# A change to a kernel

A Trainium2 kernel in Tile. Each change is traced through the code before it is run; then its result is given, and at the end why.

## The inputs

From the reference program:

~~~python
D_MODEL = 1024
BATCH = 1
SEQ = 512
DEPTH = 2
CHUNK = 64
HEAD_DIM = 64
GROUP_WIDTH = D_MODEL // 4
N_HEADS = GROUP_WIDTH // HEAD_DIM
ROPE_THETA = 10000.0
NEG_INF = -1e30
A_PREV_CHUNKS = 8
REL_CLIP = 128
MLA_NOPE_DIM = HEAD_DIM
MLA_ROPE_DIM = HEAD_DIM // 2
MLA_V_DIM = HEAD_DIM
MLA_Q_RANK = 192
MLA_KV_RANK = 128
Q_BLOCK = 128
SWA_WINDOW = 128
SWA_PREV_CHUNKS = SWA_WINDOW // CHUNK
SWA_KV_HEADS = 2
MEM_LEN = 256
MEM_HEADS = 4
SPLIT_WIDTHS = (
    GROUP_WIDTH, GROUP_WIDTH, GROUP_WIDTH, GROUP_WIDTH,
    MLA_Q_RANK, MLA_KV_RANK, MLA_ROPE_DIM, GROUP_WIDTH,
    GROUP_WIDTH, SWA_KV_HEADS * HEAD_DIM, SWA_KV_HEADS * HEAD_DIM, GROUP_WIDTH,
    GROUP_WIDTH, GROUP_WIDTH,
)
PROJ_WIDTH = sum(SPLIT_WIDTHS)
MIX_WIDTH = D_MODEL
FOURIER_WIDTH = MIX_WIDTH // 2
N_HEADS_2 = (MIX_WIDTH - FOURIER_WIDTH) // HEAD_DIM
N_KV_HEADS = 2
KV_GROUP = N_HEADS_2 // N_KV_HEADS
WINDOW = 128
BLOCK = 128
D_FF = 2816
CONV_WIDTH = 3
EPS = 1e-6
def setup_inputs(seed=0):
    out = dict(first_inputs(seed))
    for name, value in second_inputs(seed + 1).items():
        if name != "x":
            out[name + "_2"] = value
    return out
def setup_inputs(seed=0):
    import zlib
    import numpy as np
    out = dict(_drawn_inputs(seed))
    spreads = {}
    factors = {'rel_bias': 5.623,
     'mla_q_norm': 8.0,
     'w_uq': 2.736,
     'mla_kv_norm': 8.0,
     'swa_sinks': 8.0,
     'norm1_2': 3.302,
     'b_fourier_2': 3.193,
     'q_norm_2': 7.105,
     'k_norm_2': 7.786,
     'sink_2': 8.0,
     'g_fourier_out_2': 6.106,
     'g_attn_out_2': 5.27,
     'norm2_2': 5.481,
     'conv_b_2': 5.363}
    for name, (base, spread) in spreads.items():
        noise = np.random.default_rng([zlib.crc32(name.encode()), seed]).standard_normal(out[name].shape)
        drawn = base * np.exp(spread * noise) if base else spread * noise
        out[name] = __import__('jax').numpy.asarray(drawn.astype(out[name].dtype))
    for name, factor in factors.items():
        out[name] = (out[name] * factor).astype(out[name].dtype)
    return out
~~~

## The kernel

This version passes the check below. Parts that the changes do not touch are left out, as marked.

~~~python
import heapq
import math
from bisect import insort
from collections import deque
from contextlib import ExitStack
import numpy as np
import concourse.bass as bass
import concourse.tile as tile
from concourse import mybir
F32 = mybir.dt.float32
F32R = mybir.dt.float32r
I32 = mybir.dt.int32
AF = mybir.ActivationFunctionType
OP = mybir.AluOpType
AX = mybir.AxisListType
PSUM = bass.MemoryType.PSUM
D = 1024
S = 512
DEPTH = 2
MEM = 256
PROJ = 2912
FF = 2816
# ... lines 23 to 27 left out
C_B, C_BG = 1024, 1376
C_CQ, C_CKV, C_CG = 1632, 1888, 2144
C_MQ, C_MG = 2400, 2656
# ... lines 31 to 40 left out
    small = pieces(two_pi, (-9, -21, -33))
    return big, small
def _shape_constants():
    p = np.arange(128)[:, None]
    ident = np.eye(128)
# ... lines 46 to 52 left out
        return (np.arange(0, d, 2, dtype=np.float32) / np.float32(d)).astype(np.float64)
    freq = np.concatenate([10000.0 ** -exponents(64), 10000.0 ** -exponents(32)])
    freq = np.broadcast_to(freq, (128, 48))
    c1 = np.concatenate([ident, mask_a, mask_c, freq], axis=1).astype(np.float32)
# ... lines 57 to 67 left out
    dft = dft.astype(np.float32)
# ... lines 69 to 101 stand in the diff
        self.busy = [b for b in self.busy if b[1] > self.order.now - 20000]
        for b in self.busy:
            if b[0] - start >= ns:
                break
            start = max(start, b[1])
# ... lines 107 to 183 stand in the diff
            self.now = max(self.now, when)
            fn()
    def until(self, group):
        self.due()
        while self.open.get(group):
            self.wait()
            self.due()
    def due(self):
# ... lines 192 to 204 stand in the diff
                self.filled += self.now - was
                if not when:
                    return True
                item[1] = when
# ... lines 209 to 217 stand in the diff
        while self.heap:
            self.wait()
            self.due()
    def drain(self):
# ... lines 222 to 235 stand in the diff
            times = []
            if len(values) + len(turns) >= LOW and (n - len(units)) * fill > n * (self.filled - begin) and self.fill():
                continue
            for queue, tag in ((values, None), (turns, "t"), (units, "s")):
# ... lines 240 to 245 stand in the diff
                if queue is values:
                    queue.popleft()[1]()
                elif queue is turns:
                    _, turn, last = queue.popleft()
                    turn()
                    values.append((self.last + SLACK, last))
                else:
                    scores, turn, last = queue.popleft()
                    scores()
                    turns.append((self.last + SLACK, turn, last))
# ... lines 256 to 274 stand in the diff
    def f(ap):
        return ap.bitcast(F32)
# ... lines 277 to 288 stand in the diff
        mm(ps, a[1], b[0], False, stop)
    def pool_sub(dst, a, b):
        POOL.tensor_tensor(dst, a, b, OP.subtract)
    def split(dst, src, scale=None, pool=False):
# ... lines 293 to 305 left out
    with ExitStack() as top:
        cp = top.enter_context(tc.tile_pool(name="cp", bufs=1))
        xp = top.enter_context(tc.tile_pool(name="xp", bufs=1))
        wp = top.enter_context(tc.tile_pool(name="wp", bufs=1))
        sp = top.enter_context(tc.tile_pool(name="sp", bufs=40))
# ... lines 311 to 319 stand in the diff
            return g2(shape, F32R, "g2h"), g2(shape, F32R, "g2l")
# ... lines 321 to 331 stand in the diff
                load(dst, src)
            return raw
        def w_tiles(shape):
            return tuple(E.tile("w" + n, wp.tile(shape, F32R, name="w" + n, tag="w" + n, bufs=NW)) for n in ("hi", "lo"))
        def w_split(view, shape, kind=0):
            w = w_tiles(shape)
            dst = w
# ... lines 339 to 348 left out
        def cols(name, base, stride, c0, n, k0=0, nk=8):
            return dram(name, base + k0 * 128 * stride + c0, [[stride, 128], [128 * stride, nk], [1, n]])
        def w_cols(name, base, stride, c0, n, k0, nk):
            return w_raw(lambda r: [(r, cols(name, base, stride, c0, n, k0, nk))], [128, nk, n])
        def stat_half(raw, j, kind=1):
            return w_split(raw[:, :, 128 * j:128 * j + 128], [128, 8, 128], kind)
        def nat_steps(name, base, stride, c0, n, nk=8):
            ks, step = min(nk, 2048 // n // 2 * 2), max(1, 1024 // n)
            raws = [w_cols(name, base, stride, c0, n, k0, min(ks, nk - k0)) for k0 in range(0, min(nk, 2 * ks), ks)]
            yield
            for k0 in range(0, nk, ks):
                raw = raws.pop(0) if raws else w_cols(name, base, stride, c0, n, k0, min(ks, nk - k0))
                for k1 in range(0, min(ks, nk - k0), step):
                    m = min(step, nk - k0 - k1)
                    w = w_split(raw[:, k1:k1 + m], [128, m, n])
                    yield [cut(w, lambda a, k=k: a[:, k]) for k in range(m)]
        def nat_weights(*args):
            steps = nat_steps(*args)
            next(steps)
            return sum(steps, [])
        def g_stat(w, xt, evac, n=512, tag="g"):
# ... lines 370 to 375 left out
        def g_nat(ws, xt, n, evac, blocks=range(4), meanwhile=None):
# ... lines 377 to 387 left out
        XT = {}
        X = [None] * 4
        dp = top.enter_context(tc.tile_pool(name="dp", bufs=1, space=bass.MemoryType.DRAM))
        def rows(ap, t):
# ... lines 392 to 405 stand in the diff
            return cut(XT["x"], lambda a: a[:, kc])
        def xkt(kc, t):
            return cut(XT["x"], lambda a: a[:, kc, 128 * t:128 * t + 128])
# ... lines 409 to 420 left out
        def softmax(p, n, mn, src=None, sink=0):
# ... lines 422 to 431 left out
        def v_out(v, src, scale=None):
# ... lines 433 to 439 left out
        def join(y, o, r, scale):
            mine, other = slice(64 * r, 64 * r + 64), slice(64 - 64 * r, 128 - 64 * r)
            t = g2([128, 512], F32, "join")
            ACT.activation(t[mine], o[other], AF.Copy, scale=scale)
            DVE.scalar_tensor_tensor(y[mine], o[mine], scale, t[mine], OP.mult, OP.add)
        def bcast(dst, name, off, n):
            load2(dst, dram(name, off, [[0, 128], [1, n]]))
            return dst
        def first():
# ... lines 449 to 458 stand in the diff
                    DVE.tensor_scalar(dst, dst, MAGIC, None, OP.subtract)
# ... lines 460 to 515 left out
            def head_out(yt, p, r, o, sg, ys):
# ... lines 517 to 520 left out
                if r == 1:
                    while sg() is None or not E.ready(sg()[:, p]):
                        E.due()
                        E.wait()
# ... lines 525 to 597 left out
                                def values():
                                    if half == 0:
                                        o[0] = bank("o")
                                    for j in range(2):
                                        mm_values(o[0][:, 256 * half:256 * half + 256], vm[:, j, 2 * p + r],
                                                  cut(st["pt"], lambda a: a[:, j]), half == 0 and j == 0,
                                                  half == 1 and j == 1)
                                    if half == 1:
                                        head_out(yt, p, r, o[0], sg, ys)
# ... lines 607 to 609 left out
            def g_mem_kv(l, res):
                base = l * D * 512
                raw = [g4([128, 4, 256], F32, "mem") for _ in range(2)]
                mt = [g4p([128, 4, 256]) for _ in range(2)]
                rawk = w_raw(lambda r: [], [128, 8, 256])
# ... lines 615 to 635 stand in the diff
                    yield from g_stat(w, xk, lambda ps: evac(p, ps))
            def g_gates(l, c0, res, key, pairs=False):
                sg = res[key] = g4([128, 2, S], F32, "sg")
                yield from g_proj(l, c0, lambda p, ps: silu_gate(sg[:, p], ps), pairs)
            def g_half_gates(l, c0, res, key, p):
                if p == 0:
# ... lines 642 to 650 stand in the diff
            def g_av(l, res):
                va = res["va"] = [v_tile(2, 4) for _ in range(2)]
# ... lines 653 to 683 left out
            def g_b(l, res):
                gb = g2([128, 320], F32, "gb")
                bcast(gb[:, 0:192], "mla_q_norm", l * 192, 192)
# ... lines 687 to 694 stand in the diff
                    junk = g2([128, 192], F32, "junk")
                    ss = small(2)
                    ACT.activation(junk, ps[:, 0:192], AF.Square, scale=192.0 ** -0.5, accum_out=ss[:, 0:1])
                    ACT.activation(junk[:, 0:128], ps[:, 192:320], AF.Square, scale=128.0 ** -0.5,
                                   accum_out=ss[:, 1:2])
# ... lines 700 to 780 left out
                                def values():
                                    if b != 3:
                                        return
                                    o = bank("o")
                                    for j in (0, 2, 1, 3):
                                        m = 128 if j == 3 else 256
                                        mm_values(o[:, 128 * j:128 * j + m], vc[:, j, r],
                                                  cut(pts[0], lambda a: a[:, 2 * j:2 * j + m // 128].rearrange(
                                                      "p j q -> p (j q)")), j == 0, j == 3)
                                    head_out(yt, p, r, o, lambda: res.get("sgc"), ys)
# ... lines 791 to 793 left out
            def g_up(l, res):
# ... lines 795 to 811 left out
                for t in range(4):
# ... lines 813 to 826 left out
                    ACT.activation(nk[:, :, 0:64], pv[:, :, 0:64], AF.Identity, scale=rst[:, t, 1:2])
                    POOL.tensor_copy(nk[:, :, 64:96], kr[:, t:t + 1].to_broadcast([128, 4, 32]))
# ... lines 829 to 842 stand in the diff
                for _ in range(8):
                    E.fill()
# ... lines 845 to 851 left out
                E.attend(causal_units(lambda h, b: cut(qa, lambda a: rows64(a, h)[:, 128 * b:128 * b + 128]),
                                      lambda h, n: cut(ka, lambda a: rows64(a, h)[:, :n]),
# ... lines 854 to 860 stand in the diff
                E.drain()
                gains()
# ... lines 863 to 869 stand in the diff
                                      lambda h, n: cut(qk, lambda a: a[0:96, 4 + h, :n]),
                                      lambda j: vb[j // 2], lambda h, b: mask_a, lambda: res.get("sgb"), ytb), PACE[3])
                E.drain()
                ws = out_weights(l, [(ytc, [(0, 64, 512, 64), (64, 64, 640, 64)]), (ytb, [(0, 128, 256, 128)])])
                g = bcast(g4([128, D], F32, "lng"), "ln_gain", l * D, D)
# ... lines 875 to 881 stand in the diff
                    DVE.bn_aggr(mv, st6)
# ... lines 883 to 886 left out
                def outs():
                    for t in range(4):
# ... lines 889 to 912 stand in the diff
                if next(tables, 0) is None:
                    E.at(1500, table_step)
# ... lines 915 to 925 stand in the diff
            ss, junk = small(1), g4([128, D], F32, "h")
            ACT.activation(junk, X[t], AF.Square, scale=D ** -0.5, accum_out=ss)
            DVE.tensor_scalar(ss, ss, 1e-6, None, OP.add)
            rsqrt(ss, ss)
# ... lines 930 to 936 stand in the diff
                w = nh * 64
                sq, a, b = [g2([128, w], F32, "rot" + z) for z in "sab"]
# ... lines 939 to 951 left out
                def finish():
# ... lines 953 to 958 left out
                    DVE.tensor_tensor(zr, za, zs, OP.mult)
# ... lines 960 to 970 stand in the diff
                        turn128(tp[:, 128 * k:128 * k + 128], ro[:, 128 * k:128 * k + 128], ident)
# ... lines 972 to 1036 left out
            def g_fourier(l, res):
# ... lines 1038 to 1070 left out
                gf = small()
                load2(gf, dram("g_fourier_out_2", l * 512, [[1, 128], [128, 4]]))
# ... lines 1073 to 1078 stand in the diff
                        mm3(pv[:, 0:256], cut(wmi, lambda a: a[:, b, cs]), cut(q, lambda a: a[:, b]),
                            start=b == 0, stop=b == 1)
# ... lines 1081 to 1098 left out
            def squares(acc, c, y):
                if c == 0:
                    ACT.activation(acc, y, AF.Square)
                else:
                    sq = g2([128, 512], F32, "sq")
                    ACT.activation(sq, y, AF.Square)
                    POOL.tensor_tensor(acc, acc, sq, OP.add)
# ... lines 1106 to 1112 stand in the diff
                return r
            def window_units(l, res):
                qt, kt, v = res["qt"], res["kt"], res["v"]
# ... lines 1116 to 1200 left out
            def g_wo_f(l, res):
                load_x()
                ws = wo_weights(l, [(0, 128, 0, 128)])
                rstd = []
                for t in range(4):
# ... lines 1206 to 1212 stand in the diff
                y = g2([128, 512], F32, "cv")
                ACT.activation(y, ps, AF.Identity, bias=cw[:, 3, c:c + 1], scale=cw[:, 1, c:c + 1])
# ... lines 1215 to 1289 left out
                def outs():
                    rstd = []
                    for t in range(4):
                        yield from g_wo(ws, lambda k: cut(res["ya"][k // 2], lambda a: a[:, k % 2]), rstd, t,
                                        lambda: rstd.append(token_rstd(res["sqa"])))
                        turn = rms_to_xt(t, g)
                        def late(t=t, turn=turn):
                            turn()
                            if t % 2:
                                E.add(first_tiles(t // 2))
                        E.then(late, "t")
# ... lines 1301 to 1320 left out
                    st["steps"] = nat_steps("w_in_2", l * D * IN2, IN2, 512, 512)
# ... lines 1322 to 1332 left out
        layer1, res2 = first()
        layer2, rope_gains, q_evac = second()
        st = [{}, {}]
        layer1(1, res2, lambda: None, next_input(0, st[0], 1), lambda: rope_gains(0, st[0]))
        layer2(0, st[0], next_input(1, st[1], 3), lambda: rope_gains(1, st[1]))
# ... lines 1338 to 1344 stand in the diff
          'w_down_2']
# ... lines 1346 to 1356 left out
def kernel(**inputs):
# ... lines 1358 to 1360 left out
    arrays = _arrays(inputs)
    aps = {n: nc.dram_tensor(n, a.shape, mybir.dt.from_np(a.dtype), kind="ExternalInput").ap()
# ... lines 1363 to 1368 stand in the diff
~~~

## The check

Each version is built for the chip and then run in the instruction-level simulator with its race detector on. The run must end, and the outputs must be finite and agree with the reference within bounds. A version can fail by a data race, a semaphore race, a deadlock, NaN or inf, wrong values, a read of memory that it has not written, or a refusal by the build. The simulator fills memory that was never written with NaN and refuses most reads of bytes that still belong to an earlier tile. Tile gives a tile its slot at its first write; tiles of one tag take their slots in the order in which the code first writes them, while other ready work may be reordered; a deadlock over slots is found when the kernel is built.

## Change 1, to the kernel above

~~~diff
--- before.py
+++ after.py
@@ -69,33 +69,44 @@
     return c1, c2, dft
 SLACK = 300
 PIECE = 512
+ROOM = 6
 ROPE_AT = 20000
 WINDOW = 5
 LOW = 2
-PACE = [40e3, 0e3, 0e3, 0e3, 45e3]
+PACE = [0e3, 35e3, 40e3, 0e3, 45e3]
 POOL_EACH = (0, 0, 0, 0)
 NORM = (0, 1)
 BANKS = dict(g=3, s=2, t=2, o=1)
 NW, NRAW = 5, 2
-PLACES = dict(BANKS, whi=NW, wlo=NW, raw=NRAW)
-SEM = 230
-LOG = []
-MODEL = []
+NB4, NB2 = 20, 17
+PLACES = dict(BANKS, whi=NW, wlo=NW, raw=NRAW, g4=NB4, g2=NB2, small=40, st6=4, xd=2)
+LAT = dict(TT=0, TA=197, TD=196, TG=222, TQ=222, AT=281, AA=153, AD=152, AG=170, AQ=170, DT=256, DA=128, DD=127, DG=155,
+           DQ=155, GT=309, GA=77, GD=60, GG=102, GQ=102, QT=0, QA=0, QD=0, QG=0, QQ=0)
 class Engine:
-    def __init__(self, engine, order, fixed, each, rates=None):
-        self.engine, self.order, self.fixed, self.each, self.rates, self.busy = engine, order, fixed, each, rates or {}, []
+    def __init__(self, engine, order, kind):
+        self.engine, self.order, self.kind, self.busy = engine, order, kind, []
+    def cost(self, name, n, psum, few, power):
+        if self.kind == "A":
+            return 0.8342 * n + (51 if psum else 93) + 93 * few
+        if self.kind == "D":
+            few -= name == "tensor_tensor_reduce"
+            fast = name in ("tensor_scalar", "tensor_copy") and not psum
+            return 69 + (0.521 if fast else 1.0417) * n + 61 * few * (n > 1)
+        if power:
+            return 300 + 164 * n
+        return {"memset": 42 + 0.82 * n, "tensor_copy": 120 + 3.33 * n}.get(name, 150 + 2.1 * n)
     def __getattr__(self, name):
         op = getattr(self.engine, name)
         def call(*args, **kw):
             aps = [a for a in (*args, *kw.values()) if hasattr(a, "shape")]
-            n = max(math.prod(a.shape[1:]) for a in aps)
+            sizes = [math.prod(a.shape[1:]) for a in aps]
+            n = max(sizes)
             writes, reads = aps[:1], aps[1:]
             if name == "tensor_tensor_reduce" or "accum_out" in kw:
                 writes.append(reads.pop())
-            self.order.issue(self, self.fixed + self.rates.get(name, self.each) * n, writes, reads)
-            r = op(*args, **kw)
-            MODEL.append((r.ins.name, self.order.last - SEM))
-            return r
+            psum = any(self.order.tags.get(a.name) in BANKS for a in reads)
+            ns = self.cost(name, n, psum, sizes.count(1) if n > 1 else 0, OP.pow in args)
+            self.order.issue(self, ns, writes, reads, lambda: op(*args, **kw))
         return call
     def place(self, start, ns):
         start = max(start, self.order.now - 20000)
@@ -107,77 +118,126 @@
         insort(self.busy, (start, start + ns))
         return start + ns
 class Order:
-    def __init__(self):
+    def __init__(self, tc, uses):
+        self.tc, self.pins = tc, set()
+        self.filled = 0.0
+        self.uses, self.counts, self.keys, self.ctx, self.gone = uses, {}, {}, [(), 0], set()
         self.now, self.last, self.seq, self.heap, self.q = 0.0, 0.0, 0, [], deque()
-        self.seen, self.free, self.rings = {}, {}, {tag: deque([None] * n) for tag, n in PLACES.items()}
-        self.open, self.dma, self.count = {}, 0.0, [0] * 8
+        self.seen, self.free, self.rings = {}, {}, {}
+        self.open, self.dma, self.count, self.ops, self.tags = {}, 0.0, [0] * 8, [], {}
     def tile(self, tag, ap):
-        if tag in self.rings:
-            self.free[ap.name] = self.bank(tag)
-            self.gone.add(self.rings[tag].popleft())
-            self.rings[tag].append(ap.name)
+        key = self.key()
+        self.tags[ap.name], self.keys[ap.name] = tag, key
+        if self.uses is not None:
+            ring = self.rings.setdefault(tag, [])
+            if len(ring) < PLACES.get(tag, 1):
+                ring.append(ap.name)
+            else:
+                assert any(map(self.dead, ring)), "no place for " + tag
+                old = min((n for n in ring if self.dead(n)), key=self.end)
+                self.free[ap.name] = self.end(old)
+                self.gone.add(old)
+                ring[ring.index(old)] = ap.name
         return ap
+    def room(self, tag):
+        ring = self.rings.get(tag, [])
+        return PLACES[tag] - len(ring) + (sum(map(self.dead, ring)) if self.uses is not None else 0)
+    def rooms(self, tag, n):
+        while self.room(tag) < n:
+            yield self.now + 200
+    def key(self):
+        self.ctx[1] += 1
+        return self.ctx[0] + (self.ctx[1],)
+    def dead(self, name):
+        return self.counts.get(self.keys[name], 0) == self.uses.get(self.keys[name], 0)
+    def end(self, name):
+        return max(self.free.get(name, 0.0), max((t for times in self.seen.get(name, {}).values()
+                                                  for t in times.values()), default=0.0))
+    def within(self, ctx, fn):
+        was, self.ctx = self.ctx, ctx
+        try:
+            return fn()
+        finally:
+            self.ctx = was
     def bank(self, tag):
-        boxes = self.seen.get(self.rings[tag][0], {})
-        return max((t for times in boxes.values() for t in times), default=0.0)
+        ring = self.rings.get(tag, [])
+        if self.uses is None or len(ring) < PLACES[tag]:
+            return 0.0
+        return min((self.end(n) for n in ring if self.dead(n)), default=self.now + 200)
     def box(self, ap):
         (row, rows), *dims = ap.ap
         p, lo = divmod(ap.offset, row)
         steps = [s * (n - 1) for s, n in dims]
         return p, p + rows, lo + sum(s for s in steps if s < 0), lo + sum(s for s in steps if s > 0) + 1
-    def ready(self, *aps, write=False):
+    def ready(self, *aps, write=False, by="T"):
         when = 0.0
         for ap in aps:
-            if write:
-                when = max(when, self.free.get(ap.name, 0.0))
+            if write and self.free.get(ap.name):
+                when = max(when, self.free[ap.name] + 200)
             p0, p1, lo, hi = self.box(ap)
-            for (q0, q1, l, h), (wrote, read) in self.seen.get(ap.name, {}).items():
+            for (q0, q1, l, h), times in self.seen.get(ap.name, {}).items():
                 if q0 < p1 and p0 < q1 and l < hi and lo < h:
-                    when = max(when, wrote, read if write else 0.0)
+                    for (read, e), t in times.items():
+                        if write or not read:
+                            when = max(when, t + LAT[e + by])
         return when
-    gone = set()
-    filled = 0.0
-    def done(self, end, writes, reads):
+    def done(self, end, writes, reads, by):
         for a in (*writes, *reads):
             assert a.name not in self.gone, a.name
-        for k, aps in enumerate((writes, reads)):
+            if a.name in self.keys:
+                k = self.keys[a.name]
+                self.counts[k] = self.counts.get(k, 0) + 1
+        for read, aps in enumerate((writes, reads)):
             for ap in aps:
-                times = self.seen.setdefault(ap.name, {}).setdefault(self.box(ap), [0.0, 0.0])
-                times[k] = max(times[k], end)
-    def issue(self, engine, ns, writes, reads):
-        start = max(self.ready(*reads), self.ready(*writes, write=True))
-        self.last = engine.place(start, ns) + SEM
-        self.done(self.last, writes, reads)
-    def product(self, ns, out, start, *ins):
+                times = self.seen.setdefault(ap.name, {}).setdefault(self.box(ap), {})
+                times[read, by] = max(times.get((read, by), 0.0), end)
+    def emit(self, start, end, fn, aps):
+        self.ops.append((start, len(self.ops), end, fn, [a.name for a in aps]))
+    def flush(self):
+        self.ops.sort(key=lambda op: op[:2])
+        for start, k, end, fn, _ in self.ops:
+            r = fn()
+            if k in self.pins:
+                self.tc.keep_in_program_order(r)
+    def issue(self, engine, ns, writes, reads, fn):
+        start = max(self.ready(*reads, by=engine.kind), self.ready(*writes, write=True, by=engine.kind))
+        end = engine.place(start, ns)
+        self.last = end + LAT[engine.kind + "T"]
+        self.done(end, writes, reads, engine.kind)
+        self.emit(end - ns, end, fn, (*writes, *reads))
+    def product(self, fn, ns, out, start, *ins):
         when = self.ready(*ins)
         if start:
             when = max(when, self.ready(out, write=True))
-        if when > self.now + 50:
-            LOG.append((self.now, when - self.now))
         self.now = max(self.now, when) + ns
-        self.last = self.now + SEM
-        self.done(self.last, [out], ins)
-    def load(self, dst, src):
-        name = getattr(src, "name", None)
-        start = max(self.dma, self.ready(dst, write=True), self.ready(src) if name in self.seen else 0.0)
-        self.dma = start + math.prod(dst.shape) * 4 / 360
-        self.done(self.dma + 2000, [dst], [])
-        if name in self.seen:
-            self.done(self.dma + 2000, [], [src])
+        self.last = self.now
+        self.done(self.now, [out], ins, "T")
+        self.emit(self.now - ns, self.now, fn, (out, *ins))
+    def load(self, dst, src, fn, engine=None):
+        dsts, srcs = [[a] if a.name in self.tags else [] for a in (dst, src)]
+        start = max(self.dma, self.now - 20000, self.ready(*srcs, by="Q"), self.ready(*dsts, write=True, by="Q"))
+        if engine:
+            start = engine.place(start, 1040) - 1040
+        self.emit(start, start, fn, dsts + srcs)
+        self.dma = max(self.dma, start + 1100) + math.prod(dst.shape) * 4 / 360
+        end = max(start, self.dma) + 950
+        self.done(end, dsts, srcs, "Q")
     def push(self, when, fn):
         self.seq += 1
         heapq.heappush(self.heap, (when, self.seq, fn))
     def at(self, delay, fn):
-        self.push(self.now + delay, fn)
+        ctx = [self.key(), 0]
+        self.push(self.now + delay, lambda: self.within(ctx, fn))
     def then(self, fn, tag=None, group=None, on=()):
         def ready():
             if tag and self.bank(tag) > self.now:
-                self.push(self.bank(tag), ready)
+                self.push(self.bank(tag), lambda: self.within(ctx, ready))
             else:
                 fn()
                 self.open[group] -= 1
         self.open[group] = self.open.get(group, 0) + 1
-        self.push((self.ready(*on) if on else self.last) + SLACK, ready)
+        ctx = [self.key(), 0]
+        self.push((self.ready(*on) if on else self.last) + SLACK, lambda: self.within(ctx, ready))
     def force(self, group):
         while self.open.get(group):
             when, _, fn = heapq.heappop(self.heap)
@@ -192,13 +252,13 @@
         while self.heap and self.heap[0][0] <= self.now:
             heapq.heappop(self.heap)[2]()
     def add(self, *gens):
-        self.q.extend([gen, 0.0] for gen in gens)
+        self.q.extend([gen, 0.0, [self.key(), 0]] for gen in gens)
     def fill(self):
         for item in list(self.q)[:1]:
             while item[1] <= self.now:
                 was = self.now
                 try:
-                    when = next(item[0])
+                    when = self.within(item[2], lambda: next(item[0]))
                 except StopIteration:
                     self.q.remove(item)
                     break
@@ -209,9 +269,8 @@
         return False
     def wait(self, until=None):
         if not self.fill():
-            times = [t for _, t in list(self.q)[:1]] + [h[0] for h in self.heap[:1]] + ([until] if until else [])
+            times = [t for _, t, _ in list(self.q)[:1]] + [h[0] for h in self.heap[:1]] + ([until] if until else [])
             if times:
-                LOG.append((self.now, max(0, min(times) - self.now)))
                 self.now = max(self.now, min(times))
     def settle(self):
         self.due()
@@ -222,14 +281,21 @@
         while self.q:
             self.due()
             self.wait()
-    def run(self, gen):
+    def run(self, gen, fill=False):
         for when in gen:
             self.due()
             while when and when > self.now:
+                if fill:
+                    self.wait(when)
+                    self.due()
+                    continue
                 self.now = min([when] + [h[0] for h in self.heap[:1]])
                 self.due()
     def attend(self, units, fill=0.0):
-        units, turns, values = deque(units), deque(), deque()
+        def own(unit):
+            ctx = [self.key(), 0]
+            return [lambda fn=fn: self.within(ctx, fn) for fn in unit]
+        units, turns, values = deque(own(unit) for unit in units), deque(), deque()
         n, begin = len(units), self.filled
         while units or turns or values:
             self.due()
@@ -240,6 +306,8 @@
                 if not queue or queue is units and len(turns) + len(values) >= WINDOW:
                     continue
                 when = max(0 if queue is units else queue[0][0], self.bank(tag) if tag else 0)
+                if queue is units and self.room("g2") < ROOM or queue is turns and values and self.room("g4") < 2:
+                    when = self.now + 200
                 if when > self.now:
                     times.append(when)
                     continue
@@ -256,19 +324,23 @@
                 break
             else:
                 self.wait(min(times))
-def two_blocks(tc, i, out):
+def plan(arrays):
+    import concourse.bacc as bacc
+    nc = bacc.Bacc("TRN2", target_bir_lowering=False, num_devices=1)
+    aps = {n: nc.dram_tensor(n, a.shape, mybir.dt.from_np(a.dtype), kind="ExternalInput").ap()
+           for n, a in arrays.items()}
+    out = nc.dram_tensor("out_0_dram", (1, S, D), F32, kind="ExternalOutput").ap()
+    with tile.TileContext(nc) as tc:
+        return two_blocks(tc, aps, out)
+def two_blocks(tc, i, out, uses=None):
     nc = tc.nc
-    E = Order()
+    E = Order(tc, uses)
     PE = nc.tensor
-    ACT = Engine(nc.scalar, E, 50, 0.84)
-    DVE = Engine(nc.vector, E, 60, 1.05, {"tensor_scalar": 0.53, "tensor_copy": 0.53, "tensor_tensor_reduce": 0.43})
-    POOL = Engine(nc.gpsimd, E, 150, 2.1, {"memset": 1.0})
+    ACT, DVE, POOL = Engine(nc.scalar, E, "A"), Engine(nc.vector, E, "D"), Engine(nc.gpsimd, E, "G")
     def load(dst, src):
-        E.load(dst, src)
-        nc.sync.dma_start(dst, src)
+        E.load(dst, src, lambda: nc.sync.dma_start(dst, src))
     def load2(dst, src):
-        E.load(dst, src)
-        nc.gpsimd.dma_start(dst, src)
+        E.load(dst, src, lambda: nc.gpsimd.dma_start(dst, src), POOL)
     def dram(name, off, ap):
         t = i[name]
         return bass.AP(tensor=t.tensor, offset=t.offset + off, ap=ap)
@@ -277,12 +349,10 @@
     def cut(pair, fn):
         return fn(pair[0]), fn(pair[1])
     def mm(ps, a, b, start=True, stop=True):
-        E.product(max(256, ps.shape[1]) / 2.4 + 0.4, ps, start, a, b)
-        r = PE.matmul(ps, a, b, start=start, stop=stop)
-        MODEL.append((r.ins.name, E.now))
+        E.product(lambda: PE.matmul(ps, a, b, start=start, stop=stop), max(256, ps.shape[1]) / 2.4 + 2.4,
+                  ps, start, a, b)
     def turn128(dst, src, identity):
-        PE.transpose(dst, src, identity)
-        E.product(107, dst, True, src)
+        E.product(lambda: PE.transpose(dst, src, identity), 109, dst, True, src, identity)
     def mm3(ps, a, b, start=False, stop=False):
         mm(ps, a[0], b[0], start, False)
         mm(ps, a[0], b[1], False, False)
@@ -311,9 +381,9 @@
         pp = top.enter_context(tc.tile_pool(name="pp", bufs=1, space=PSUM))
         bp = top.enter_context(tc.tile_pool(name="bp", bufs=1))
         def g4(shape, dt, name="g4"):
-            return bp.tile(shape, dt, name=name, tag="g4", bufs=NB4)
+            return E.tile("g4", bp.tile(shape, dt, name=name, tag="g4", bufs=NB4))
         def g2(shape, dt, name="g2"):
-            return bp.tile(shape, dt, name=name, tag="g2", bufs=NB2)
+            return E.tile("g2", bp.tile(shape, dt, name=name, tag="g2", bufs=NB2))
         def g4p(shape):
             return g4(shape, F32R, "g4h"), g4(shape, F32R, "g4l")
         def g2p(shape):
@@ -321,11 +391,10 @@
         def bank(tag="g"):
             return E.tile(tag, pp.tile([128, 512], F32, name="bank_" + tag, tag=tag, bufs=BANKS[tag]))
         def small(n=4):
-            return sp.tile([128, n], F32, name="small", tag="small")
-        ident = cp.tile([128, 128], F32, name="ident")
-        mhalf = cp.tile([128, 10], F32, name="mhalf")
+            return E.tile("small", sp.tile([128, n], F32, name="small", tag="small"))
+        ident = E.tile("ident", cp.tile([128, 128], F32, name="ident"))
+        mhalf = E.tile("mhalf", cp.tile([128, 10], F32, name="mhalf"))
         POOL.memset(mhalf, -0.5)
-        load2(ident, dram("c1", 0, [[944, 128], [1, 128]]))
         def w_raw(pieces, shape):
             raw = E.tile("raw", wp.tile(shape, F32, name="raw", tag="raw", bufs=NRAW))
             for dst, src in pieces(raw):
@@ -392,14 +461,14 @@
             return bass.AP(tensor=ap.tensor, offset=ap.offset + t * 128 * D, ap=[[D, 128], [1, D]])
         def store_x(t):
             if t == 0:
-                XT["d"] = dp.tile([S, D], F32, name="xd", tag="xd", bufs=2)
+                XT["d"] = E.tile("xd", dp.tile([S, D], F32, name="xd", tag="xd", bufs=2))
             load(XT["d"][128 * t:128 * t + 128], X[t])
         def load_x(src=None):
             for t in range(4):
                 X[t] = g4([128, D], F32, "x")
                 load(X[t], XT["d"][128 * t:128 * t + 128] if src is None else rows(src, t))
         def xt_tiles():
-            return tuple(xp.tile([128, 8, S], F32R, name="xt" + n, tag="xt" + n) for n in "hl")
+            return tuple(E.tile("xt" + n, xp.tile([128, 8, S], F32R, name="xt" + n, tag="xt" + n)) for n in "hl")
         def new_xt():
             XT["x"] = xt_tiles()
         def xk(kc):
@@ -449,10 +518,11 @@
             cc = g4([128, 816], F32, "c1")
             mask_a, mask_c, freq = cc[:, 0:512], cc[:, 512:768], cc[:, 768:816]
             rope = g4([128, 4, 192], F32, "rope")
-            pos_i = bp.tile([128, 4], I32, name="pos_i")
+            pos_i = E.tile("pos_i", bp.tile([128, 4], I32, name="pos_i"))
             def rope_tables():
                 pos = small()
                 DVE.tensor_copy(pos, pos_i)
+                E.pins.add(len(E.ops) - 1)
                 ang, n1, n2, n3, tmp = [g2([128, 192], F32, "trig") for _ in range(5)]
                 def rne(dst, src, inv):
                     DVE.tensor_scalar(dst, src, inv, MAGIC, OP.mult, OP.add)
@@ -615,21 +685,26 @@
                 for h in range(2):
                     load(raw[h], cols("mem_t", 0, 256, 0, 256, 4 * h, 4))
                     load(rawk[:, 4 * h:4 * h + 4], cols("w_mem_kv", base, 512, 0, 256, 4 * h, 4))
+                steps = nat_steps("w_mem_kv", base, 512, 256, 256)
+                next(steps)
                 for h in range(2):
                     split(mt[h], raw[h])
                 yield
                 km = g2p([128, 2, 256])
                 for p in range(2):
+                    yield from E.rooms("whi", 1)
                     yield from g_stat(stat_half(rawk, p), lambda kc: cut(mt[kc // 4], lambda a: a[:, kc % 4]),
                                       lambda ps: split(cut(km, lambda a: a[:, p]), ps[:, :256]), n=256)
                 vm = v_tile(2, 4)
-                ws = nat_weights("w_mem_kv", base, 512, 256, 256)
+                yield from E.rooms("whi", 2)
+                ws = sum(steps, [])
                 yield from g_nat(ws, lambda k, b: cut(mt[k // 4], lambda a: a[:, k % 4, 128 * b:128 * b + 128]), 256,
                                  lambda b, ps: v_out(vm[:, b], ps.rearrange("p (h e) -> p h e", h=4)),
                                  range(2))
                 res["km"], res["vm"] = km, vm
-            def g_proj(l, c0, evac, pairs=False):
-                raw = w_cols("w_in", l * D * PROJ, PROJ, c0, 256, 0, 8)
+            def g_proj(l, c0, evac, pairs=False, raw=None):
+                if raw is None:
+                    raw = w_cols("w_in", l * D * PROJ, PROJ, c0, 256, 0, 8)
                 v = raw.rearrange("p k (s t e) -> p k t s e", s=2, t=2)
                 for p in range(2):
                     w = w_split(v[:, :, p], [128, 8, 128], 1) if pairs else stat_half(raw, p)
@@ -642,9 +717,9 @@
                     res[key] = g4([128, 2, S], F32, "sg")
                 raw = w_cols("w_in", l * D * PROJ, PROJ, c0 + 128 * p, 128, 0, 8)
                 yield from g_stat(stat_half(raw, 0), xk, lambda ps: silu_gate(res[key][:, p], ps))
-            def g_qk(l, c0, scale, res, key):
+            def g_qk(l, c0, scale, res, key, raw=None):
                 q = res[key] = g4p([128, 2, S])
-                yield from g_proj(l, c0, lambda p, ps: split(cut(q, lambda a: a[:, p]), ps, scale))
+                yield from g_proj(l, c0, lambda p, ps: split(cut(q, lambda a: a[:, p]), ps, scale), raw=raw)
             def g_proj_nat(l, c0, n, evac):
                 ws = nat_weights("w_in", l * D * PROJ, PROJ, c0, n)
                 yield from g_nat(ws, xkt, n, evac)
@@ -687,8 +762,8 @@
                 bcast(gb[:, 192:320], "mla_kv_norm", l * 128, 128)
                 ct = res["ct"] = g4p([128, 2, S])
                 kvt = res["kvt"] = g2p([128, S])
-                kr = res["kr"] = bp.tile([128, 4, 32], F32, name="kr", tag="kr", bufs=1)
-                rst = res["rst"] = bp.tile([128, 4, 2], F32, name="rst", tag="rst", bufs=1)
+                kr = res["kr"] = E.tile("kr", bp.tile([128, 4, 32], F32, name="kr", tag="kr", bufs=1))
+                rst = res["rst"] = E.tile("rst", bp.tile([128, 4, 2], F32, name="rst", tag="rst", bufs=1))
                 def evac(t, ps):
                     nat = g2([128, 384], F32, "nat")
                     DVE.tensor_tensor(nat[:, 0:320], ps[:, 0:320], gb, OP.mult)
@@ -829,14 +904,14 @@
                     E.then(lambda src=nk, q=q: late(src, 4, q), "t")
                     v_out(vb[t // 2][:, t % 2], pv[:, :, 64:128], rst[:, t, 1:2])
                     yield
-            def layer1(l, res, boundary, nxt, gains):
+            def layer1(l, res, boundary, nxt, gains, raw=None):
                 nb = {}
                 def bias(h, b):
                     if b == 0 and h < 3:
                         nb[h + 1] = bias_tile(l, h + 1)
                     return nb[h]
                 nb[0] = bias_tile(l, 0)
-                E.run(g_qk(l, C_MQ, -0.125, res, "qm"))
+                E.run(g_qk(l, C_MQ, -0.125, res, "qm", raw))
                 ytm = g4p([128, 2, S])
                 E.add(g_gates(l, C_MG, res, "sgm"), g_qk(l, C_AQ, -0.125, res, "qa"),
                       g_qk(l, C_AK, 1.0, res, "ka"), g_av(l, res))
@@ -854,7 +929,7 @@
                                       lambda j: va[j // 2], bias, lambda: res.get("sga"), yta), PACE[1])
                 E.drain()
                 E.add(g_gates(l, C_CG, res, "sgc", True), g_b(l, res), g_half_gates(l, C_BG, res, "sgb", 0),
-                      g_up(l, res))
+                      g_half_gates(l, C_BG, res, "sgb", 1), g_up(l, res))
                 E.until("c")
                 ytc = g4p([128, 2, S])
                 E.attend(sink_units(l, res, ytc), PACE[2])
@@ -863,7 +938,7 @@
                 ytb = g4p([128, 2, S])
                 load_x(i["x"] if l == 0 else None)
                 ws = out_weights(l, [(ytm, [(0, 128, 768, 128)]), (yta, [(0, 128, 0, 128)])])
-                E.add(g_half_gates(l, C_BG, res, "sgb", 1), *[g_out(ws, t, True) for t in range(4)])
+                E.add(*[g_out(ws, t, True) for t in range(4)])
                 E.settle()
                 qk, vb = res["qk"], res["vb"]
                 E.attend(causal_units(lambda h, b: cut(qk, lambda a: a[0:96, h, 128 * b:128 * b + 128]),
@@ -875,7 +950,7 @@
                 bb = bcast(g4([128, D], F32, "lnb"), "ln_bias", l * D, D)
                 new_xt()
                 def norm(t):
-                    st6 = sp.tile([128, 2, 6], F32, name="st6", tag="st6", bufs=4)
+                    st6 = E.tile("st6", sp.tile([128, 2, 6], F32, name="st6", tag="st6", bufs=4))
                     mv, r = small(2), small(1)
                     for h in range(2):
                         DVE.bn_stats(st6[:, h], X[t][:, 512 * h:512 * h + 512])
@@ -889,24 +964,30 @@
                         yield from g_out(ws, t, False)
                         norm(t)
                         nxt(t)
-                E.run(outs())
                 boundary()
+                E.run(outs(), l == 0)
                 E.settle()
-            load2(cc, dram("c1", 128, [[944, 128], [1, 816]]))
-            load2(pos_i, dram("positions", 0, [[1, 128], [128, 4]]))
             res = {}
             kv = g_mem_kv(0, res)
             next(kv)
             new_xt()
-            raws = []
-            for h in range(4):
-                raws.append(g4([128, 2, S], F32, "x_t"))
-                load(raws[h], cols("x_t", 0, S, 0, S, 2 * h, 2))
+            def get_x(h):
+                raw = g4([128, 2, S], F32, "x_t")
+                load(raw, cols("x_t", 0, S, 0, S, 2 * h, 2))
+                split(cut(XT["x"], lambda a: a[:, 2 * h:2 * h + 2]), raw)
             E.add(kv)
-            for h in range(4):
-                for _ in range(8):
-                    E.fill()
-                split(cut(XT["x"], lambda a: a[:, 2 * h:2 * h + 2]), raws[h])
+            get_x(0)
+            get_x(1)
+            while E.room("raw") < 1:
+                E.wait()
+            halves = [cols("w_in", 0, PROJ, C_MQ + 128 * p, 128) for p in range(2)]
+            raw = w_raw(lambda r: [(r[:, :, 0:128], halves[0])], [128, 8, 256])
+            get_x(2)
+            get_x(3)
+            load(raw[:, :, 128:256], halves[1])
+            load(ident, dram("c1", 0, [[944, 128], [1, 128]]))
+            load(cc, dram("c1", 128, [[944, 128], [1, 816]]))
+            load(pos_i, dram("positions", 0, [[1, 128], [128, 4]]))
             E.drain()
             tables = rope_tables()
             def table_step():
@@ -915,11 +996,13 @@
             E.at(ROPE_AT, table_step)
             res2 = {}
             def between():
-                E.add(g_mem_kv(1, res2))
+                kv = g_mem_kv(1, res2)
+                next(kv)
+                E.add(kv)
             def go(t):
                 store_x(t)
                 E.then(lambda: to_xt(t, X[t]), "t")
-            layer1(0, res, between, go, lambda: None)
+            layer1(0, res, between, go, lambda: None, raw)
             E.drain()
             return layer1, res2
         def rms_to_xt(t, gain):
@@ -930,7 +1013,7 @@
             DVE.scalar_tensor_tensor(junk, X[t], ss, gain, OP.mult, OP.mult)
             return lambda: to_xt(t, junk)
         def second():
-            ones = cp.tile([128, 1], F32, name="ones")
+            ones = E.tile("ones", cp.tile([128, 1], F32, name="ones"))
             POOL.memset(ones, 1.0)
             const = {}
             def heads(t, nat, nh, tab, turn):
@@ -960,11 +1043,11 @@
                     E.then(lambda: turn(sq), "t")
                 E.then(finish)
             def q_evac(l, res, t, ps):
+                if "qt" not in res:
+                    res["qt"] = E.within([("qt", l), 0], lambda: [g4p([128, 2, S]) for _ in range(2)])
                 nat = g2([128, 512], F32, "natq")
                 ACT.activation(nat, ps, AF.Copy)
                 def q_turn(ro):
-                    if "qt" not in res:
-                        res["qt"] = [g4p([128, 2, S]) for _ in range(2)]
                     q = slice(128 * t, 128 * t + 128)
                     tp = bank("t")
                     for k in range(4):
@@ -1073,6 +1156,7 @@
                 sqs = res["sqf"] = g2([128, 512], F32, "sqf")
                 yield E.ready(*wmi, *wpl, *p, *q, *ny)
                 for c in range(4):
+                    yield from E.rooms("g2", 4)
                     cs = slice(128 * c, 128 * c + 128)
                     pv = bank()
                     for b in range(2):
@@ -1106,7 +1190,7 @@
             def token_rstd(acc):
                 ps = bank()
                 for t in range(4):
-                    PE.matmul(ps[:, t:t + 1], acc[:, 128 * t:128 * t + 128], ones, start=True, stop=True)
+                    mm(ps[:, t:t + 1], acc[:, 128 * t:128 * t + 128], ones)
                 r = small()
                 DVE.tensor_scalar(r, ps[:, 0:4], 1.0 / 512, 1e-6, OP.mult, OP.add)
                 rsqrt(r, r)
@@ -1206,7 +1290,7 @@
                     yield from g_wo(ws, lambda k: cut(res["yf"], lambda a: a[:, k]), rstd, t,
                                     lambda: rstd.append(token_rstd(res["sqf"])))
             def conv_weights(l):
-                cw = bp.tile([128, 4, 44], F32, name="cw", tag="cw", bufs=1)
+                cw = E.tile("cw", bp.tile([128, 4, 44], F32, name="cw", tag="cw", bufs=1))
                 load2(cw, dram("conv", l * 128 * 176, [[176, 128], [44, 4], [1, 44]]))
                 return cw
             def conv(ps, cw, c):
@@ -1338,7 +1422,9 @@
         E.settle()
         E.drain()
         layer2(1, st[1], lambda t: load(rows(out, t), X[t]), lambda: None)
-NB4, NB2 = 20, 17
+        if uses is not None:
+            E.flush()
+    return E.counts
 _NAMES = ['x', 'mem', 'positions', 'w_in', 'mla_q_norm', 'w_uq', 'mla_kv_norm', 'w_ukv', 'swa_sinks', 'w_mem_kv',
           'w_out', 'ln_gain', 'ln_bias', 'norm1_2', 'w_in_2', 'w_fourier_2', 'b_fourier_2', 'q_norm_2', 'k_norm_2',
           'sink_2', 'g_fourier_out_2', 'g_attn_out_2', 'w_o_2', 'norm2_2', 'w_up_2', 'conv_w_2', 'conv_b_2',
@@ -1363,6 +1449,6 @@
            for n, a in arrays.items()}
     out = nc.dram_tensor("out_0_dram", (1, S, D), F32, kind="ExternalOutput").ap()
     with tile.TileContext(nc) as tc:
-        two_blocks(tc, aps, out)
+        two_blocks(tc, aps, out, plan(arrays))
     r = run_bass_kernel_spmd(nc, [arrays], core_ids=[0])
     return r.results[0]["out_0_dram"]
~~~

### Trace

1. The hunks, in order.
- Constants: `ROOM`, a new `PACE`, `NB4, NB2 = 20, 17` moved up, a wider `PLACES`, and a table `LAT`. `SEM`, `LOG` and `MODEL` go.
- `Engine`: a `kind` and a `cost`; the instruction becomes a lambda passed to `issue`.
- `Order`: rings for all tags, `keys`, `counts`, contexts, `emit`, `flush`, `pins`; `product` and `load` take a function.
- `run` gets `fill`; `attend` gets contexts and room tests on g2 and g4.
- `plan` is a dry run that returns counts. The real run gets them as `uses`.
- g4, g2, small, ident, mhalf, xd, xt, pos_i, kr, rst, st6, ones and cw pass through `E.tile`.
- `g_mem_kv` prefetches its value weights; `g_proj`/`g_qk` accept `raw`; half gate 1 moves before `g_up`; `boundary()` moves before `outs()`.
- The start: `get_x`, split `raw` loads, and ident, cc and pos_i on sync.
- `qt` is allocated in its own context; `token_rstd` uses `mm`; `g_fourier` waits for g2 rooms; `E.flush()` ends the build.

2. Does sorting break data order? `flush` sorts by `(start, index)`. A reader has start at least `t + LAT[e+by]`, where t is the writer's end. Costs are positive, so the writer's start is below its end even for `TT=0`. The subtraction `self.now - ns` can lose a rounding bit, while the nearest dependent PE starts are over 100 ns apart. A writer after a reader uses `write or not read`, which includes the reads. RAW, WAR and WAW on tracked tiles keep their call order.

3. `LAT` needs 25 keys, from T, A, D, G and Q on each side. The rows TT..TQ, AT..AQ, DT..DQ, GT..GQ and QT..QQ are all there. The keys `times[read, by]` match the unpacking `(read, e)`. No KeyError.

4. PE order. `product` omits `ready(out)` when start is False. `now` only rises: in `run` it is set to the minimum of `when` and a heap head that `due` has left above `now`. Each PE start is therefore later than the one before, and PE sorted order equals call order. The `start` flags per bank are in the same sequence. The Trainium skill's PSUM page says a `first_mm` clears the bits of the bank over its quadrants. In `token_rstd` each of four columns is one complete matmul, so nothing is still accumulating. Closed.

5. DMA. For a sync load, emission is at start and the end is at least start + 1100 + 950. For a gpsimd load, `place(start, 1040) - 1040` is its start on POOL. Sources in `self.tags` are waited for, which covers the `xd` loads that follow `store_x`. Weights and `out` are not tiles, and no program line reads `out` back. The DMA page's rule that a dependent DMA waits for the completion semaphore is left to Tile, which sees store before load in the flushed order.

6. Late binding: does a deferred lambda see changed variables? `lambda: op(*args, **kw)` binds one call's args. `mm`, `turn128` and `load` capture their own parameters. `X[t]` is evaluated when the arguments are formed. None is rebound before flush.

7. Undeferred instructions. The printed direct call, `PE.matmul` in `token_rstd`, is turned into `mm`. An undeferred call would run before flush. None remains in the printed lines; the left-out ones cannot be seen.

8. Slots. Example tag g2, 17 slots. Tiles 1 to 17 fill the ring. Tile 18 needs a dead one, takes the one with the smallest `end`, and its writes start at least 200 later. A middle tile inherits `free` through `end(old)`, so chains stay sequential. In flushed order, at most 17 are live between first write and last use. A bank's first matmul has start True (`half == 0 and j == 0`, `b == 0`), so it takes the free time as well. Slots in Tile go by first write, and every needed release precedes that write in the flushed order. That order alone is a valid schedule, so no slot cycle arises from it.

9. Are the counts right, given that the plan has other timing? Keys come from a context path plus a counter. `add`, `at`, `then` and `own` each take a key in their creator and run in their own context, and `within` restores it. `head_out` may call `E.wait()`, but foreign work runs in its own contexts. `next(kv)` happens in the caller both times. The shared object whose creator depends on timing is `qt`; it is keyed `("qt", l)`, and `ctx[0] + (1,)` is a legal tuple sum. `bias_tile` is created by the unit with b == 0, a fixed unit. A wrong count would be stopped by `assert a.name not in self.gone`.

10. The dry run: `uses` is None, rings stay empty, `room` returns `PLACES[tag]`, and `bank` returns 0. Nothing asserts and nothing is emitted. `plan` leaves its context with no instruction. The tags used with `room` (raw, whi, g2, g4) are all in `PLACES`.

11. Start of the first block. `next(kv)` takes rawk and one value raw: ks = min(8, 2048//256) = 8, one chunk. Both raw slots are held. `while E.room("raw") < 1: E.wait()` lets kv advance; after `stat_half(rawk, 1)` all reads of rawk are counted and it is dead. That needs whi slots, 5 of them, nearly unused here. g4 holds cc, rope, two raw, four mt and one or two x_t: about 10 of 20. The loop ends.

12. The new `raw`: columns 0:128 from `C_MQ`, 128:256 from `C_MQ + 128`. That is the same 256 columns as before, and both loads are issued before `g_qk` reads them. The tile shape [128, 8, 256] is the old maximum.

13. ident, cc and pos_i are loaded after some of kv. Is ident read unwritten? `turn128` now passes `identity` to `product`, and transposes start after those loads are called. pos_i is int32 on both sides, so sync does no cast. The pin records `len(E.ops) - 1`, the copy just emitted. `keep_in_program_order` is not defined in the printed lines and cannot be judged from them.

14. Half gate 1 before `g_up`: p=0 comes before it in the same queue and creates `res["sgb"]`. It reads xk, and `g_up`, which takes the xt ring of one by `xt_tiles()` for `qk`, now comes after it in the same queue, so the ring finds its old tile dead. Previously it ran after `load_x`; XT is the same in both places.

15. `boundary()` before `outs()`: kv takes six g4. The visible live ones are four X, ytc 2, ytb 2, gain and bias 2, cc and rope 2, total 12. 12 + 6 = 18, under 20. Both raw slots are needed; out-weight raws have been split by then, as far as the visible order shows. Then `E.run(outs(), True)` fills kv between the steps. `outs` needs no new g4 in the visible part, and `to_xt(t, X[t])` reads X.

16. Can `attend` wait for ever on `room("g2") < ROOM`? It needs 6 of 17 free before a new score unit. Turns and values go on and release g2, and filler advances too. Their complete footprint lies partly in left-out lines, as does that of layer2 for the `no place for` assertion. No printed sum reaches the limit.

17. Space: no pool has a larger shape or buffer count. PSUM remains 3+2+2+1 = 8 banks.

18. Weighing. The riskiest new access is the first write of a recycled tile after global sorting. It closes at `when = max(when, self.free[ap.name] + 200)` together with the planned counts. The residual risk is a full ring or a stalled room test in code that is left out, and then the unseen pin method. Nothing in the printed lines fails, so the forecast is a pass.

Verdict before the run: it passes the check (chance of passing: 80 in 100).

### Result

The version passed the check.

## Why change 1 passed

A near version produced NaN or inf:

~~~text
output 0 (1, 512, 1024): relative error nan (under 2e-2 is asked for); farthest at (0, 0, 0): nan for 6.484310150146484; 524288 of 524288 elements are not finite
~~~

From that version to this one (the hunks that bear on the fault; 19 others are left out):

~~~diff
--- before.py
+++ after.py
@@ -1464,5 +1450,5 @@
     out = nc.dram_tensor("out_0_dram", (1, S, D), F32, kind="ExternalOutput").ap()
     with tile.TileContext(nc) as tc:
-        two_blocks(tc, aps, out)
+        two_blocks(tc, aps, out, plan(arrays))
     r = run_bass_kernel_spmd(nc, [arrays], core_ids=[0])
     return r.results[0]["out_0_dram"]
~~~

Every instruction is now only recorded: `issue`, `product` and `load` pass a lambda to `emit`, and nothing is built until `flush` calls `r = fn()`. That call stands under `if uses is not None:`. The line that keeps the kernel real is therefore `two_blocks(tc, aps, out, plan(arrays))`: `plan` runs with `uses` None and returns `E.counts`, and the second run gets those counts, reuses slots by them and flushes.

The near version calls `two_blocks(tc, aps, out)`. The guard and the deferral are not among the differences printed as bearing on the fault, so its `uses` stays None, `flush` is skipped and the final loads into `rows(out, t)` are never issued. The message fits: 524288 of 524288 elements are not finite, which is 512 x 1024, the whole output, starting at (0, 0, 0). The rule that decides is the code's guard plus the checker's NaN fill of unwritten memory. The other 19 hunks are not printed; none of them can matter in a program with no instructions.

Once flushed, order rests on the sort key and on starts that follow `ready`, including `self.free[ap.name] + 200` for a reused slot. The near run issues no instruction, so it tests neither, and their removal is not run.

On a chip. No chip run of this version is shown, and a pass in the simulator leaves that open.

The trace in hindsight. The forecast was right. Steps 2, 4 and 8 carried it: dependent operations keep their order through the sort, and reused places start after their old tile. Step 10 states that the dry run emits nothing, and step 1 that its counts become `uses`, but the closing step does not name the argument that makes `flush` run.

Step 9 is false in "A wrong count would be stopped by `assert a.name not in self.gone`". Only a planned count that is too low can reach it. One too high leaves `dead` false and can end in "no place for" or a waiting room test.

The pass settles the doubts on `keep_in_program_order`, on ring room in left-out code (steps 15, 16) and on unseen direct calls (step 7) for this check only.

To carry over. When a change defers all instructions to a flush behind a condition, follow the argument from the real entry point to that condition, and confirm that only the dry run skips it.
